# A change to a kernel

A Trainium2 kernel in raw Bass. Each change is traced through the code before it is run; then its result is given, and at the end why.

## The inputs

From the reference program:

~~~python
D_MODEL = 1024
BATCH = 1
SEQ = 512
DEPTH = 2
CHUNK = 64
N_MIXERS = 4
Q_BLOCK = 128
EPS = 1e-6
SUBLN_EPS = 1e-5
NEG = -1e30
N_BUCKETS = 32
MAX_DISTANCE = 128
N_ATT_HEADS = 8
DA_HEADS = N_ATT_HEADS
DA_DIM = D_MODEL // (2 * DA_HEADS)
DA_VDIM = 2 * DA_DIM
CONV_WIDTH = 31
SA_HEADS = N_ATT_HEADS
SA_DIM = D_MODEL // SA_HEADS
SA_LATENT = 256
IDX_HEADS = 8
IDX_DIM = 64
TOPK_MAX = 256
SA_QBLOCK = 64
SA_IN = D_MODEL + SA_LATENT + IDX_HEADS * IDX_DIM + IDX_DIM + IDX_HEADS
SG_CHUNK = 128
SG_WIDTH = 2 * D_MODEL
SG_GROUPS = 8
FFN_DIM = 2816
FFN_CONV = 3
kernel_name = "hybrid_streaming_interleaved_trunk"
~~~

The reference program's inputs, by name, type and shape:

~~~text
x: float32 [1, 512, 1024]
c: float32 [1, 1024]
rel_table: float32 [32, 8]
ada_w: float32 [2, 1024, 6144]
ada_b: float32 [2, 6144]
norm_g: float32 [2, 2, 1024]
final_g: float32 [1024]
da_w_in: float32 [1, 1024, 3072]
da_lam: float32 [1, 4, 64]
da_subln_g: float32 [1, 128]
da_w_out: float32 [1, 1024, 1024]
cv_w_pw1: float32 [1, 1024, 2048]
cv_b_pw1: float32 [1, 2048]
cv_w_dw: float32 [1, 31, 1024]
cv_b_dw: float32 [1, 1024]
cv_ln_g: float32 [1, 1024]
cv_ln_b: float32 [1, 1024]
cv_w_pw2: float32 [1, 1024, 1024]
cv_b_pw2: float32 [1, 1024]
sa_w_in: float32 [0, 1024, 1864]
sa_kv_g: float32 [0, 256]
sa_w_uk: float32 [0, 256, 8, 128]
sa_w_uv: float32 [0, 256, 8, 128]
sa_w_out: float32 [0, 1024, 1024]
sg_w_in: float32 [0, 1024, 4096]
sg_b_in: float32 [0, 4096]
sg_ln_g: float32 [0, 2048]
sg_ln_b: float32 [0, 2048]
sg_w_s: float32 [0, 8, 128, 128]
sg_b_s: float32 [0, 8, 128]
sg_w_out: float32 [0, 2048, 1024]
sg_b_out: float32 [0, 1024]
ff_w_up: float32 [2, 1024, 5632]
ff_w_dw: float32 [2, 3, 5632]
ff_b_dw: float32 [2, 5632]
ff_w_down: float32 [2, 2816, 1024]
~~~

## The kernel

This version passes the check below. Parts that the changes do not touch are left out, as marked.

~~~python
from contextlib import ExitStack
from math import exp
import numpy as np
import concourse.bass as bass
from concourse import mybir
F32 = mybir.dt.float32
F32R = mybir.dt.float32r
ALU = mybir.AluOpType
ACT = mybir.ActivationFunctionType
P = 128
D = 1024
S = 512
# ... lines 13 to 63 left out
SHIFT = (0, 24, 48, 72)
GATE = (16, 40, 64, 88)
HI_AT = (0, 2 * DK, 3 * DK, 5 * DK)
POOL_TAPS, PE_TAPS = 7, 5
MORE_PE_TAPS = {6: 2, 7: 5}
def pe_taps_of(t):
    return PE_TAPS + MORE_PE_TAPS.get(t, 0)
PRODS = POOL_TAPS
SHIFT_TILES = 3
class Count:
    def __init__(self):
        self.start, self.step, self.i, self.n = 0, 0, 0, 0
    def body(self, i):
        self.i, self.n = i, 0
    def loop(self, step):
        self.start, self.n, self.step = self.start + self.n, 0, step
    def tick(self):
        self.n += 1
        return 1
    def now(self, back=0):
        v = self.start + self.n - back
        return v + self.i * self.step if self.step else v
    def end_loop(self, bodies):
        assert self.n == self.step, (self.n, self.step)
        self.start += bodies * self.step
        self.step, self.i, self.n = 0, 0, 0
def trunk(nc, w_tiles, ada_w, params, x_in, consts, table, lam, scratch, out):
    with ExitStack() as ctx:
        cursor = [(nc.sbuf_base + 63) // 64 * 64]
        def at(name, shape, dtype, offset):
            return nc.alloc_sbuf_tensor_at(name, shape, dtype, offset=offset)
        offset_of = {}
        def sb(name, shape, dtype=F32):
            t = at(name, shape, dtype, cursor[0])
            offset_of[name] = cursor[0]
            cursor[0] += (4 * int(np.prod(shape[1:])) + 63) // 64 * 64
            return t
        def sem(name):
            return ctx.enter_context(nc.semaphore(name))
        x = sb("x", [P, DK, S])
        prm = sb("prm", [P, PARAM_COLS])
        mod = sb("mod", [P, 96])
        gain = sb("gain", [P, 4, DK])
        small = sb("small", [P, 64])
        cact = sb("cact", [P, DK])
# ... lines 109 to 114 stand in the diff
        end = cursor[0]
        w_raw = sb("w_raw", [P, 2, DK, P])
        w_hi = sb("w_hi", [P, 6, DK, P], F32R)
        w_lo = sb("w_lo", [P, 6, DK, P], F32R)
        h_base = cursor[0]
        h_hi = sb("h_hi", [P, DK, S], F32R)
        h_lo = sb("h_lo", [P, DK, S], F32R)
        pad_g = sb("pad_g", [P, S + 2])
        pad_v = sb("pad_v", [P, S + 2])
        tmp0 = sb("tmp0", [P, S])
        tmp1 = sb("tmp1", [P, S])
        rms = sb("rms", [P, S])
        tmps = (tmp0, tmp1)
        taps_g = (tmp0[:], pad_g[:, 2:S + 2])
        taps_v = (tmp1[:], pad_v[:, 2:S + 2])
        assert cursor[0] <= nc.sbuf_usable_end, (cursor[0], nc.sbuf_usable_end)
        cursor[0] = big
        qk = {}
        qk_base = cursor[0]
        for n in ("q_hi", "q_lo", "k_hi", "k_lo"):
            qk[n] = sb(n, [P, 2, S], F32R)
        q_hi, q_lo, k_hi, k_lo = (qk[n] for n in ("q_hi", "q_lo", "k_hi", "k_lo"))
        v_t = sb("v_t", [P, S])
        v_hi = sb("v_hi", [P, QT, P], F32R)
        v_lo = sb("v_lo", [P, QT, P], F32R)
        bias = sb("bias", [P, HEADS, S])
        z = sb("z", [P, 2 * P * TRI[QT]])
        pt_hi = sb("pt_hi", [P, QT, S], F32R)
        pt_lo = sb("pt_lo", [P, QT, S], F32R)
        ada_buf = sb("ada_buf", [P, 2, 2, S])
        o_base = cursor[0]
        o_t = sb("o_t", [P, HEADS, S])
# ... lines 147 to 152 stand in the diff
        o_at = o_base + 4 * (RELS_PAD + 2 * P)
        v_even = at("v_even", [P, S], F32, offset_of["v_hi"])
        v_odd = at("v_odd", [P, S], F32, offset_of["v_lo"])
        tab = at("tab", [N_BUCKETS, HEADS], F32, o_at)
        rel_rows = at("rel_rows", [HEADS, RELS_PAD], F32, o_at + 64)
        lam_t = at("lam_t", [P, 4, HD], F32, o_at + 64 + 4 * RELS_PAD)
        lam_p = at("lam_p", [P, 2, HD], F32, o_at + 64 + 4 * RELS_PAD + 16 * HD)
        first_sums = (acc[:], v_t[:], v_even[:], v_odd[:])
        piece_bytes = 4 * 2 * S
        homes_of_pieces = [offset_of["ada_buf"] + piece_bytes * n for n in range(2)]
        homes_of_pieces += [offset_of[t] + piece_bytes * (2 + n) for t in ("h_hi", "h_lo") for n in range(2)]
        homes_of_pieces += [qk_base + piece_bytes * n for n in range(4)]
        homes_of_pieces += [offset_of["z"] + piece_bytes * n for n in range(6)]
        ada_first = [at(f"ada_first{p}", [P, 2, S], F32, o) for p, o in enumerate(homes_of_pieces)]
        a_lo_at = offset_of["a_lo"]
        ada_mid = at("ada_mid", [P, 2, 2, S], F32, a_lo_at + 4 * S * 2 * MID)
        acc_mid = at("acc_mid", [P, S], F32, a_lo_at + 4 * S * (2 * MID + 4))
        ada_late = at("ada_late", [P, 4, 2, S], F32, h_base)
        acc_late = at("acc_late", [P, LATE, S], F32, h_base + 4 * 2 * S * 4)
        cursor[0] = big
        u_pad = sb("u_pad", [P, 2, TAPS - 1 + S])
        y = sb("y", [P, DK, S])
        acc_p = sb("acc_p", [P, 2, S])
        prod = sb("prod", [P, PRODS, S])
        sig = sb("sig", [P, S])
        diag = sb("diag", [P, 2, pe_taps_of(DK - 1), P])
        delta = sb("delta", [P, S])
        rstd = sb("rstd", [P, S])
        dev_sq = sb("dev_sq", [P, DK, S])
        assert cursor[0] <= end
        psum = ctx.enter_context(nc.psum_tensor("psum", [P, 8, S], F32))
        SC, PT, OB = 3, 5, 7
        FIRST_TURNS, FIRST_SQ, FIRST_SUM, FIRST_OUT, TABLE_AT = (4, 5), 4, 5, 3, 6
        BIAS_AT = (6, 3, 6, 3, 6, 3, 6, 6)
        WARM = 3
        def turn(n, m):
            return psum[:, 4 + m % 3] if n else psum[:, FIRST_TURNS[m % 2]]
        ACC_B, ACC_A, TAPS_PE, SHIFT_AT = 4, 5, 6, 7
        SUM_AT, SQ_AT = 0, 1
        DELTA_AT, RSTD_AT, SILU_AT = 4, 5, 6
        params_in, consts_in = sem("params_in"), sem("consts_in")
        x_landed = [sem(f"x_landed{n}") for n in range(4)]
        raw_landed = [sem("raw_landed0"), sem("raw_landed1")]
        ada_first_landed = [sem(f"ada_first_landed{n}") for n in range(16)]
        lam_in, first_sum = sem("lam_in"), sem("first_sum")
        ada_landed = [sem(f"ada_landed{n}") for n in range(2)]
        ada_mid_landed = [sem(f"ada_mid_landed{n}") for n in range(2)]
        ada_late_landed = [sem(f"ada_late_landed{n}") for n in range(4)]
        rel_out, rel_back, store = sem("rel_out"), sem("rel_back"), sem("store")
        ones_ready = sem("ones_ready")
        pool_mean = sem("pool_mean")
        mask_done = sem("mask_done")
        lo_done = sem("lo_done")
        bias_ready = sem("bias_ready")
        pool_conv = sem("pool_conv")
        hi_done = sem("hi_done")
        act_setup = sem("act_setup")
        sq_ready = sem("sq_ready")
        log_ready = sem("log_ready")
        rms_ready = sem("rms_ready")
        h_hi_ready = sem("h_hi_ready")
# ... lines 214 to 219 stand in the diff
        diag_ready = sem("diag_ready")
        delta_copied = sem("delta_copied")
        devsq_ready, ln_rstd, ln_silu = sem("devsq_ready"), sem("ln_rstd"), sem("ln_silu")
        used = sem("used")
        ada_mm = sem("ada_mm")
        q_done, k_done, sc_done, pt_done = sem("q_done"), sem("k_done"), sem("sc_done"), sem("pt_done")
        o_done, ms_done, ysum_mm, dsq_mm = sem("o_done"), sem("ms_done"), sem("ysum_mm"), sem("dsq_mm")
        dve_step = sem("dve_step")
        dve_setup = sem("dve_setup")
        ada_used = sem("ada_used")
        sq_added = sem("sq_added")
        t_ready, h_ready = sem("t_ready"), sem("h_ready")
        sc_read = sem("sc_read")
        pt_read = sem("pt_read")
        qk_lo, p_ready, o_normed = sem("qk_lo"), sem("p_ready"), sem("o_normed")
        x_done = sem("x_done")
        conv_g, taps_done, act_ready = sem("conv_g"), sem("taps_done"), sem("act_ready")
        gated = sem("gated")
        u_ready, y_ready = sem("u_ready"), sem("y_ready")
        delta_ready = sem("delta_ready")
        taps_mm = sem("taps_mm")
        shift_ready, dev_ready, var_ready, ln_t = sem("shift_ready"), sem("dev_ready"), sem("var_ready"), sem("ln_t")
        def col(name, n=0):
            if isinstance(n, int):
                return prm[:, PARAMS[name] + n:PARAMS[name] + n + 1]
            return prm[:, bass.ds(n + PARAMS[name], 1)]
        def mcol(n):
            return mod[:, n:n + 1] if isinstance(n, int) else mod[:, bass.ds(n, 1)]
        def tile_of(t, n):
            return t[:, n, :] if isinstance(n, int) else t[:, bass.ds(n, 1), :].rearrange("p o s -> p (o s)")
        def f(t):
            return t.bitcast(F32)
        def lin(i, base, step):
            return base + step * i if isinstance(i, int) else i * step + base
        def piece(t, n):
            return t[n] if isinstance(n, int) else t[bass.ds(n, 1)].rearrange("o p n -> p (o n)")
        EPS5, NEG_LAM, SUB_G, EPS6, LSUM, LEXP, TABLE = 0, 1, 2, 3, 4, 6, 50
        GATE_COL = 40
        NM, SM, RS = 8, 16, 24
        def sm(n, k=1):
            return small[:, n:n + k]
        def slot_of(ph, i, l):
            pg = ph.per_group
            if ph is OUT and isinstance(i, int) and i == 1 and l < 2:
                return 2 + 3 * l
# ... lines 265 to 379 left out
        def _(pool):
            nc.gpsimd.memset(ones[:], 1.0).then_inc(ones_ready, 1)
            def lo_tile(ph, i, l):
# ... lines 383 to 385 left out
                nc.gpsimd.tensor_tensor(w_lo[:, slot, 0:k], w_raw[:, (ph.tile + l) % 2, 0:k],
                                        f(w_hi[:, slot, 0:k]), ALU.subtract).then_inc(lo_done, 1)
# ... lines 388 to 440 left out
            for m in range(DK // 2, DK):
                nc.gpsimd.tensor_tensor(y[:, m], y[:, m], delta[:], ALU.subtract).then_inc(pool_mean, 1)
# ... lines 443 to 449 left out
        def _(act):
# ... lines 451 to 453 left out
            def split_tile(ph, i, l):
# ... lines 455 to 458 left out
                nc.scalar.activation(w_hi[:, slot, 0:k], w_raw[:, t % 2, 0:k], ACT.Copy).then_inc(hi_done, 1)
# ... lines 460 to 465 left out
            def load_table(function):
                nc.scalar.activation(sm(TABLE), ones[:, 0:1], function)
            def inverse_rms(n):
                act.wait_ge(sq_added, DK * (n + 1))
                nc.scalar.activation(rms[:], psum[:, OB], ACT.Ln, bias=sm(EPS6), scale=1.0 / D).then_inc(log_ready, 1)
                act.wait_ge(log_ready, n + 1 if n < 3 else n + 2)
                nc.scalar.activation(psum[:, OB], rms[:], ACT.Exp, scale=-0.5).then_inc(rms_ready, 1)
            for m in range(DK):
                act.wait_ge(x_landed[m // 2], 16)
                if m >= 3:
                    act.wait_ge(sq_added, m - 1)
                nc.scalar.activation(tmps[m % 2][:] if m else psum[:, FIRST_SQ], x[:, m], ACT.Square)\
                  .then_inc(sq_ready, 1)
            act.wait_ge(first_sum, 1)
            act.wait_ge(dve_step, 2)
            nc.scalar.activation(rms[:], psum[:, OB], ACT.Ln, bias=sm(EPS6), scale=1.0 / D).then_inc(log_ready, 1)
            act.wait_ge(log_ready, 1)
            nc.scalar.activation(psum[:, OB], rms[:], ACT.Exp, scale=-0.5).then_inc(rms_ready, 1)
            for l in range(2):
                split_tile(HEAD, 0, l)
            def hi_of_h(n, m):
                act.wait_ge(t_ready, 8 * n + m + 1)
                nc.scalar.activation(h_hi[:, m], turn(n, m), ACT.Identity,
                                     bias=mod[:, SHIFT[n] + m:SHIFT[n] + m + 1]).then_inc(h_hi_ready, 1)
            def rel_rows_out():
                act.wait_ge(pt_done, 1)
                nc.scalar.activation(rel_rows[:, 0:S], psum[0:HEADS, TABLE_AT, :], ACT.Copy).then_inc(pt_read, 1)
                act.wait_ge(pt_done, 2)
                nc.scalar.activation(rel_rows[:, S:RELS_PAD], psum[0:HEADS, 2, 0:RELS_PAD - S], ACT.Copy)\
                  .then_inc(pt_read, 1)
                act.wait_ge(pt_read, 2)
                act.dma_start(scratch, rel_rows[:]).then_inc(rel_out, 16)
            def bias_turned(h):
                act.wait_ge(pt_done, 3 + h)
                nc.scalar.activation(bias[:, h], psum[:, BIAS_AT[h]], ACT.Copy).then_inc(pt_read, 1)
            hi_of_h(0, 0)
            split_tile(HEAD, 0, 2)
            hi_of_h(0, 1)
            rel_rows_out()
            for m in range(2, DK // 2):
                hi_of_h(0, m)
            act.wait_ge(dve_setup, 1)
            nc.scalar.activation(sm(LEXP, 2), sm(LSUM, 2), ACT.Exp).then_inc(ms_read, 1)
            bias_turned(0)
            for m in range(DK // 2, DK):
                hi_of_h(0, m)
                bias_turned(m - DK // 2 + 1)
                if m == DK // 2 + 1:
                    split_tile(HEAD, 0, 3)
            split_tile(HEAD, 0, 4)
            def norm_act(n, then=None):
                inverse_rms(n)
                if n == 4:
                    return
                for m in range(DK):
                    hi_of_h(n, m)
                    if m == 2:
                        slots_free(then, 0, 1)
                    if m in (2, 4):
                        split_tile(then, 0, then.per_group + (m - 2) // 2)
            def qk_hi_of(it, c, par):
                act.wait_ge(q_done, lin(it, c + 1, 2))
                nc.scalar.activation(q_hi[:, par], psum[:, 0], ACT.Copy, scale=HD ** -0.5).then_inc(qk_hi, 1)
                act.wait_ge(k_done, lin(it, c + 1, 2))
                nc.scalar.activation(k_hi[:, par], psum[:, 1], ACT.Copy).then_inc(qk_hi, 1)
            qk_hi_of(0, 0, 0)
            for h in range(5, HEADS):
                bias_turned(h)
            split_tile(HEAD, 0, 5)
            def copy_v(it, c):
                act.wait_ge(used, lin(it, c + 1, 2))
                nc.scalar.activation(v_t[:], psum[:, 2], ACT.Copy).then_inc(v_copied, 1)
            def o_high(m):
                act.wait_ge(o_normed, m + 2)
                nc.scalar.activation(h_hi[:, m], o_t[:, m], ACT.Copy).then_inc(h_hi_ready, 1)
            def attend_act(it, c, splits, next_qk, highs=False):
                def exp_of(i, mp):
                    act.wait_ge(sc_read, lin(it, SC0 + 8 * c + 2 * i + mp + 1, 16))
                    if mp and i:
                        act.wait_ge(p_ready, lin(it, 4 * c + i, 8))
                    to = psum[:, OB, 0:P * (i + 1)] if mp else z_of(i, mp)
                    nc.scalar.activation(to, z_of(i, mp), ACT.Exp, bias=sm(NM + 2 * i + mp), scale=-1.0,
                                         accum_out=sm(SM + 2 * i + mp)).then_inc(exps, 1)
                def pt_hi_of(i):
                    act.wait_ge(pt_done, lin(it, PT0 + 5 * c + 2 + i, 10))
                    nc.scalar.activation(pt_hi[:, 0:i + 1, P * i:P * (i + 1)],
                                         psum[:, PT + (i + 1) % 2, 0:P * (i + 1)].rearrange("p (j q) -> p j q", q=P),
                                         ACT.Copy).then_inc(pt_hi_done, 1)
                def high(m):
                    if highs and m + EARLY < HEADS - 1:
                        o_high(m + EARLY)
                splits = list(splits)
                exp_of(0, 0)
                exp_of(0, 1)
                high(0)
                act.wait_ge(pt_done, lin(it, PT0 + 5 * c + 1, 10))
                nc.scalar.activation(v_hi[:].rearrange("p j d -> p (j d)"), psum[:, PT],
                                     ACT.Copy).then_inc(v_hi_done, 1)
                high(1)
                if splits:
                    split_tile(*splits.pop(0))
                exp_of(1, 0)
                exp_of(1, 1)
                high(2)
                pt_hi_of(0)
                high(3)
                if splits:
                    split_tile(*splits.pop(0))
                exp_of(2, 0)
                exp_of(2, 1)
                high(4)
                pt_hi_of(1)
                high(5)
                exp_of(3, 0)
                exp_of(3, 1)
                high(6)
                if splits:
                    split_tile(*splits.pop(0))
                pt_hi_of(2)
                if next_qk:
                    qk_hi_of(*next_qk)
                pt_hi_of(3)
                if highs:
                    for l in range(2):
                        split_tile(OUT, 1, l)
# ... lines 591 to 597 stand in the diff
                    o_high(m)
                load_table(ACT.Ln)
                act.wait_ge(ms_done, lin(it, c + 1, 2))
                nc.scalar.activation(o_sq[:], psum[:, OB], ACT.Ln, bias=sm(EPS5),
                                     scale=1.0 / (2 * HD)).then_inc(ms_read, 1)
                act.wait_ge(ms_read, lin(it, c + 2, 2))
                nc.scalar.activation(o_sq[:], o_sq[:], ACT.Exp, scale=-0.5).then_inc(o_inv, 1)
            copy_v(0, 0)
            with act.Fori(0, 3) as it:
                attend_act(it, 0, [(HEAD_FROM_2, it, j) for j in range(3)], (it, 1, 1))
                attend_act(it, 1, [(HEAD_FROM_2, it, 3 + j) for j in range(3)], (it + 1, 0, 0))
            attend_act(3, 0, [(OUT, 0, 0), (OUT, 0, 1)], (3, 1, 1))
            attend_act(3, 1, [(OUT, 0, 2), (OUT, 0, 3)], None, highs=True)
            o_high(HEADS - 1)
            def squares(i, c, base, per_group):
                for j in range(per_group):
                    n = per_group * c + j
                    act.wait_ge(x_done, lin(i, base + n + 1, 2 * per_group))
                    act.wait_ge(sq_added, lin(i, base + DK + n - 1, 2 * per_group))
                    nc.scalar.activation(tmps[n % 2][:], tile_of(x, lin(i, n, 2 * per_group)),
                                         ACT.Square).then_inc(sq_ready, 1)
            def residual_phase(ph, then, base, per_group):
                if ph.bodies == 2:
                    for c in range(2):
                        squares(0, c, base, per_group)
                        if ph is not OUT or c:
                            split_group(ph, 1, c)
                else:
                    with act.Fori(0, ph.bodies - 1) as i:
                        for c in range(2):
                            squares(i, c, base, per_group)
                            split_group(ph, i + 1, c)
                for c in range(2):
                    if c:
                        load_table(ACT.Ln)
                    squares(ph.bodies - 1, c, base, per_group)
                    if then and c == 0:
                        split_group(then, 0, 0)
            def up_phase(ph, then, layer):
                def group(i, c, nxt):
                    w = [col("ff", lin(i, 8 * (FM * layer + c) + n, 16)) for n in range(8)]
                    m = lin(i, c, 2)
                    act.wait_ge(used, lin(i, ph.group + c + 1, 2))
                    if not (isinstance(i, int) and i == 0):
                        act.wait_ge(act_ready, lin(i, FM * layer + c - 1, 2))
# ... lines 643 to 652 left out
                    nc.scalar.activation(tile_of(a_hi, m), psum[:, 2 * c], ACT.Copy).then_inc(a_hi_done, 1)
# ... lines 654 to 669 left out
            def conv_group(i, c, nxt, beside=()):
# ... lines 671 to 678 left out
                for n in range(pe_taps_of(2 * i + c) if isinstance(i, int) else PE_TAPS):
                    nc.scalar.activation(diag[:, c, n], ident[:], ACT.Copy,
# ... lines 681 to 683 left out
                for n in range(POOL_TAPS):
# ... lines 685 to 691 left out
                    else:
                        nc.scalar.activation(prod[:, b % PRODS], u_pad[:, c, n:n + S], ACT.Copy,
# ... lines 694 to 702 left out
            def dev_square(n):
# ... lines 704 to 708 left out
                nc.scalar.activation(dev_sq[:, n], y[:, m], ACT.Square).then_inc(devsq_ready, 1)
# ... lines 710 to 717 left out
            nc.scalar.activation(psum[:, DELTA_AT], delta[:], ACT.Copy).then_inc(delta_copied, 1)
# ... lines 719 to 723 left out
            for m in range(DK):
# ... lines 725 to 730 left out
                nc.scalar.activation(h_hi[:, m], at_, ACT.Copy).then_inc(h_hi_ready, 1)
# ... lines 732 to 737 left out
        def _(pe):
# ... lines 739 to 744 left out
            def ada_product(bank, *totals, at_=0):
                for j in range(at_, at_ + 4):
                    for n, total in enumerate(totals):
                        last = nc.tensor.matmul(psum[:, bank, j:j + 1], total[:, P * (j - at_):P * (j - at_ + 1)], ones[:, 0:1],
                                                start=(n == 0), stop=(n == len(totals) - 1))
                last.then_inc(ada_mm, 1)
            def square_sum(n, last):
                first = DK * (n + 1) - last
                pe.wait_ge(sq_added, first)
                nc.tensor.matmul(psum[:, OB], ones[:], rms[:], start=True, stop=False)
                for m in range(DK - last, DK):
                    pe.wait_ge(sq_ready, DK * n + m + 1)
                    nc.tensor.matmul(psum[:, OB], ones[:], tmps[m % 2][:], start=False,
                                     stop=(m == DK - 1)).then_inc(sq_added, 1)
            def keep_warm(n):
                with pe.Fori(0, n):
                    nc.tensor.matmul(psum[:, WARM, 0:P], ones[:], ones[:], start=True, stop=True)
# ... lines 762 to 776 left out
            def first_product(ch):
                pe.wait_ge(ada_used, 8 * (ch + 1))
                for j in range(4):
                    last = nc.tensor.matmul(first_to(ch + ch // 3, j), first_sums[ch][:, P * j:P * (j + 1)],
                                            ones[:, 0:1], start=ch >= 2, stop=True)
# ... lines 782 to 789 left out
            def stay_warm(n, bank=TABLE_AT):
                with pe.Fori(0, n):
                    nc.tensor.matmul(psum[:, bank, 0:P], ones[:], ones[:], start=True, stop=True)
            pe.wait_ge(ones_ready, 1)
# ... lines 794 to 797 left out
            nc.tensor.matmul(psum[:, OB], ones[:], rms[:], start=True, stop=True).then_inc(first_sum, 1)
# ... lines 799 to 821 left out
            weights_ready(HEAD, 0, 0, 2)
            first_qk(0)
            first_qk(1)
            weights_ready(HEAD, 0, 0, 3)
            pe.wait_ge(pt_read, 2)
            first_v(0)
            first_v(1)
            for k in range(2, 4):
                first_qk(k)
                first_v(k)
            last_parts()
            first_product(2)
            turn_bias(0)
            first_product(3)
            for h in (1, 2):
                turn_bias(h)
            for k in range(4, DK):
                first_qk(k)
                if k < DK - 1:
                    turn_bias(k - 1)
            for k in range(4, DK):
                first_v(k)
                if k in (4, 6):
                    turn_bias(4 + k // 2)
            pe.wait_ge(consts_in, 48)
            def head_products(it, c, steps, base=0):
                h = lin(it, c + base, 2)
                ph, cc = HEAD, (c + base) % 2
                i2 = it if base + c < 2 else it + 1
                weights_ready(ph, i2, cc, 2)
                pe.wait_ge(qk_lo, lin(it, 2 * (c + base), 4))
                for k in range(DK):
                    q_last = mm3(psum[:, 0], 3 * cc, k, h_hi[:, k], h_lo[:, k], k == 0, k == DK - 1)
                    if k == DK - 1:
                        q_last.then_inc(q_done, 1)
                    k_last = mm3(psum[:, 1], 3 * cc + 1, k, h_hi[:, k], h_lo[:, k], k == 0, k == DK - 1)
                    if k == DK - 1:
                        k_last.then_inc(k_done, 1)
                    for step in steps.get(k, ()):
                        step()
                weights_ready(ph, i2, cc, 3)
                pe.wait_ge(v_copied, h)
                for k in range(DK):
                    v_last = mm3(psum[:, 2], 3 * cc + 2, k, h_hi[:, k], h_lo[:, k], k == 0, k == DK - 1)
                    if k == DK - 1:
                        v_last.then_inc(used, 1)
                    for step in steps.get(DK + k, ()):
                        step()
            def attention_steps(it, c):
                def scores(i):
                    w = P * (i + 1)
                    if i == 0:
                        pe.wait_ge(qk_lo, lin(it, 2 * c + 2, 4))
                    for mp in range(2):
                        pe.wait_ge(sc_read, lin(it, SC0 + 8 * c + 2 * i + mp - 1, 16))
                        rows = slice(HD * mp, HD * (mp + 1))
                        q = [t[rows, c, P * i:P * (i + 1)] for t in (q_hi, q_lo)]
                        k = [t[rows, c, 0:w] for t in (k_hi, k_lo)]
                        dst = psum[:, SC + mp, 0:w]
                        nc.tensor.matmul(dst, q[0], k[0], start=True, stop=False)
                        nc.tensor.matmul(dst, q[0], k[1], start=False, stop=False)
                        nc.tensor.matmul(dst, q[1], k[0], start=False, stop=True).then_inc(sc_done, 1)
                def entry_free(e):
                    pe.wait_ge(pt_read, lin(it, PT0 + 6 * c + e - 1, 12))
                def turn_v():
                    pe.wait_ge(v_copied, lin(it, c + 1, 2))
                    entry_free(0)
                    for j in range(QT):
                        last = nc.tensor.transpose(psum[:, PT, P * j:P * (j + 1)], v_t[:, P * j:P * (j + 1)], ident[:])
                    last.then_inc(pt_done, 1)
                def turn_p(i):
                    pe.wait_ge(p_ready, lin(it, 4 * c + i + 1, 8))
                    entry_free(1 + i)
                    for j in range(i + 1):
                        last = nc.tensor.transpose(psum[:, PT + (i + 1) % 2, P * j:P * (j + 1)],
                                                   z_of(i, 0)[:, P * j:P * (j + 1)], ident[:])
                    last.then_inc(pt_done, 1)
                def output():
                    pe.wait_ge(pt_read, lin(it, PT0 + 6 * c + 5, 12))
                    pe.wait_ge(ms_read, lin(it, c + 1, 2))
                    for j in range(QT):
                        dst = psum[:, OB, P * j:S]
                        nc.tensor.matmul(dst, v_hi[:, j], pt_hi[:, j, P * j:S], start=(j == 0), stop=False)
                        nc.tensor.matmul(dst, v_hi[:, j], pt_lo[:, j, P * j:S], start=False, stop=False)
                        last = nc.tensor.matmul(dst, v_lo[:, j], pt_hi[:, j, P * j:S], start=False, stop=(j == QT - 1))
                    last.then_inc(o_done, 1)
                def ada():
                    pe.wait_ge(ada_used, lin(it, 8 * (CH0 + c + 1), 16))
# ... lines 910 to 917 stand in the diff
            with pe.Fori(0, 3) as it:
                head_products(it, 0, attention_steps(it, 0), base=1)
                head_products(it, 1, attention_steps(it, 1), base=1)
            head_products(3, 0, attention_steps(3, 0), base=1)
            def out_chunk(c, k):
                if k == 0:
                    weights_ready(OUT, 0, c, 2)
                pe.wait_ge(h_ready, DK + k + 1)
                for j in range(2):
                    last = mm3(psum[:, 2 * c + j], 3 * c + j, k, h_hi[:, k], h_lo[:, k], k == 0, k == DK - 1)
                if k == DK - 1:
                    last.then_inc(used, 1)
            pe.wait_ge(qk_lo, 2 * HEADS)
            chunks = {0: ((0, 0),), 1: ((0, 1),), 2: ((0, 2),), 3: ((0, 3),), 5: ((0, 4),), 7: ((0, 5), (0, 6)),
                      10: ((1, 0), (1, 1)), 12: ((1, 2),), 14: (), 15: tuple((1, k) for k in range(3, 7))}
            for gap, steps in sorted(attention_steps(3, 1).items()):
                for step in steps if gap != 14 else ():
                    step()
                for c, k in chunks[gap]:
                    if (c, k) == (1, 0):
                        pe.wait_ge(sc_read, SC0 + 8 * HEADS)
                    out_chunk(c, k)
            for c in range(2):
                out_chunk(c, DK - 1)
            attention_steps(3, 1)[14][0]()
            def pair(ph, i, c, ready=None, beside=()):
                weights_ready(ph, i, c, 2)
                for k in range(DK):
                    if ready is not None:
                        pe.wait_ge(h_ready, ready + k + 1)
                    for j in range(2):
                        last = mm3(psum[:, 2 * c + j], slot_of(ph, i, 2 * c + j), k, h_hi[:, k], h_lo[:, k],
                                   k == 0, k == DK - 1)
                    if k == DK // 2 - 1:
                        for step in beside:
                            step()
                last.then_inc(used, 1)
            def pairs(ph, ready, bank_sem, bank_at, bank_step):
                for c in range(2):
                    if ready is not None:
                        pair(ph, 0, c, ready)
                if ph.bodies == 2:
                    for c in range(2):
                        pe.wait_ge(bank_sem, bank_at + bank_step * (c + 1))
                        pair(ph, 1, c)
# ... lines 963 to 1023 left out
            def shift_sum(m):
                pe.wait_ge(y_ready, m + 3)
                last = nc.tensor.matmul(psum[:, SHIFT_AT], ones[:], y[:, m], start=(m == 0),
# ... lines 1027 to 1029 left out
            def dev_sums(n):
# ... lines 1031 to 1035 left out
                if m >= SHIFT_TILES:
                    last = nc.tensor.matmul(psum[:, SUM_AT], ones[:], y[:, m], start=(n == 0), stop=(n == DK - 1))
# ... lines 1038 to 1041 left out
                nc.tensor.matmul(psum[:, SQ_AT], ones[:], dev_sq[:, n], start=(n == 0),
# ... lines 1043 to 1070 left out
        def _(dve):
# ... lines 1072 to 1082 left out
            def add_squares(n, buf):
                dve.wait_ge(sq_ready, n)
                V.tensor_tensor(rms[:], rms[:], tmps[buf][:], ALU.add).then_inc(sq_added, 1)
# ... lines 1086 to 1094 left out
            def first_squares():
                for m in range(1, DK):
# ... lines 1097 to 1099 left out
                    V.tensor_tensor(rms[:] if m == DK - 1 else psum[:, FIRST_SQ], psum[:, FIRST_SQ], tmps[m % 2][:],
# ... lines 1101 to 1142 left out
            def norm_tiles(n, lo, hi):
                for m in range(lo, hi + 1):
                    if m < hi:
                        if m >= (3 if n else 2):
                            dve.wait_ge(h_ready, HI_AT[n] + m - (2 if n else 1))
                        V.scalar_tensor_tensor(out=turn(n, m), in0=x[:, m], scalar=gain[:, n, m:m + 1],
                                               in1=psum[:, OB],
                                               op0=ALU.mult, op1=ALU.mult).then_inc(t_ready, 1)
                    if m > lo:
# ... lines 1152 to 1154 left out
                        V.scalar_tensor_tensor(out=h_lo[:, m - 1], in0=turn(n, m - 1),
                                               scalar=mod[:, SHIFT[n] + m - 1:SHIFT[n] + m],
                                               in1=f(h_hi[:, m - 1]), op0=ALU.add, op1=ALU.subtract)\
# ... lines 1158 to 1174 left out
            V.tensor_tensor(sm(NEG_LAM), sm(LEXP + 1), sm(LEXP), ALU.subtract).then_inc(dve_step, own.tick())
            dve.wait_ge(dve_step, own.now())
            V.tensor_scalar(sm(NEG_LAM), sm(NEG_LAM), -LAMBDA_INIT, None, ALU.add).then_inc(dve_step, own.tick())
            def norm(n):
# ... lines 1179 to 1184 left out
                for m in range(DK):
                    V.scalar_tensor_tensor(out=x[:, m], in0=x[:, m], scalar=col("final_g", m),
                                           in1=psum[:, OB], op0=ALU.mult, op1=ALU.mult).then_inc(t_ready, 1)
            def qk_lo_of(it, c, par):
                dve.wait_ge(qk_hi, lin(it, 2 * c + 1, 4))
                V.scalar_tensor_tensor(out=q_lo[:, par], in0=psum[:, 0], scalar=HD ** -0.5, in1=f(q_hi[:, par]),
                                       op0=ALU.mult, op1=ALU.subtract).then_inc(qk_lo, 1)
                dve.wait_ge(qk_hi, lin(it, 2 * c + 2, 4))
                V.tensor_tensor(k_lo[:, par], psum[:, 1], f(k_hi[:, par]), ALU.subtract).then_inc(qk_lo, 1)
# ... lines 1194 to 1204 left out
            def o_low(m):
                dve.wait_ge(h_hi_ready, DK + m + 1)
                V.tensor_tensor(h_lo[:, m], o_t[:, m], f(h_hi[:, m]), ALU.subtract).then_inc(h_ready, 1)
            def attend(it, c, next_qk, lows=False):
                def mix(i):
# ... lines 1210 to 1212 left out
                    e1 = psum[:, OB, 0:P * (i + 1)]
# ... lines 1214 to 1218 left out
                def pt_lo_of(i):
                    dve.wait_ge(pt_hi_done, lin(it, 4 * c + i + 1, 8))
                    cols = slice(P * i, P * (i + 1))
                    V.tensor_tensor(pt_lo[:, 0:i + 1, cols],
                                    psum[:, PT + (i + 1) % 2, 0:P * (i + 1)].rearrange("p (j q) -> p j q", q=P),
                                    f(pt_hi[:, 0:i + 1, cols]), ALU.subtract).then_inc(pt_read, 1)
                def ada(n):
                    dve.wait_ge(ada_landed[n % 2], lin(it, 16 * (2 * c + n // 2 + 1), 64))
                    for kk in range(2):
                        ada_part(ada_buf[:, n % 2, kk], 2 * n + kk, acc[:],
                                 lin(it, 8 * (CH0 + c) + 2 * n + kk, 16))
                def low(m):
                    if lows and m + EARLY < HEADS - 1:
                        o_low(m + EARLY)
                low(0)
                logits(it, c, 1)
                low(1)
                dve.wait_ge(v_hi_done, lin(it, c + 1, 2))
                V.tensor_tensor(v_lo[:].rearrange("p j d -> p (j d)"), psum[:, PT],
                                f(v_hi[:].rearrange("p j d -> p (j d)")), ALU.subtract).then_inc(pt_read, 1)
                mix(0)
                logits(it, c, 2)
                low(2)
                mix(1)
                pt_lo_of(0)
                ada(0)
                logits(it, c, 3)
                low(3)
                mix(2)
                pt_lo_of(1)
                low(4)
                low(5)
                ada(1)
                mix(3)
                pt_lo_of(2)
                low(6)
                if next_qk:
                    qk_lo_of(*next_qk)
                pt_lo_of(3)
                ada(2)
                def rest_of_ada():
                    ada(3)
                    dve.wait_ge(ada_mm, lin(it, CH0 + c + 1, 2))
                    ch4 = lin(it, 4 * (CH0 + c), 8)
                    to = mod[:, ch4:ch4 + 4] if isinstance(it, int) else mod[:, bass.ds(ch4, 4)]
                    b4 = lin(it, PARAMS["ada_b"] + 4 * (CH0 + c), 8)
                    ab = prm[:, b4:b4 + 4] if isinstance(it, int) else prm[:, bass.ds(b4, 4)]
# ... lines 1266 to 1271 stand in the diff
                    o_low(m)
                dve.wait_ge(o_copied, lin(it, c + 1, 2))
                dve.wait_ge(o_inv, lin(it, c + 1, 2))
                o_g = tile_of(o_t, lin(it, c, 2))
                V.scalar_tensor_tensor(out=o_g, in0=o_g, scalar=sm(SUB_G), in1=o_sq[:],
                                       op0=ALU.mult, op1=ALU.mult).then_inc(o_normed, 1)
                if lows:
                    o_low(HEADS - 1)
                    rest_of_ada()
            logits(0, 0, 0)
            own.loop(24)
            with dve.Fori(0, 3) as it:
                own.body(it)
                attend(it, 0, (it, 1, 1))
                attend(it, 1, (it + 1, 0, 0))
            own.end_loop(3)
            attend(3, 0, (3, 1, 1))
            attend(3, 1, None, lows=True)
            def clear_sum(n):
                dve.wait_ge(t_ready, DK * n)
                V.memset(rms[:], 0.0).then_inc(dve_step, own.tick())
                dve.wait_ge(dve_step, own.now())
            def add_group(i, c, base, per_group):
                for j in range(per_group):
                    n = per_group * c + j
                    dve.wait_ge(sq_added, lin(i, base + DK + n, 2 * per_group))
                    add_squares(lin(i, base + DK + n + 1, 2 * per_group), n % 2)
            def residual(i, c, ph, base, per_group, gate, last=False):
                dve.wait_ge(used, lin(i, ph.group + c + 1, 2))
                for j in range(per_group):
                    n = per_group * c + j
                    xt = tile_of(x, lin(i, n, 2 * per_group))
                    V.scalar_tensor_tensor(out=xt, in0=psum[:, 2 * c + j], scalar=mcol(lin(i, gate + n, 2 * per_group)),
                                           in1=xt, op0=ALU.mult, op1=ALU.add).then_inc(x_done, 1)
                if not last:
                    add_group(i, c, base, per_group)
            def ada_piece(buf, total, n, first_at):
                for kk in range(2):
                    ada_part(buf[:, kk], 2 * n + kk, total[:], first_at + (2 * n + kk))
            def mid_pieces(i, c):
                for n in (2 * c, 2 * c + 1):
                    dve.wait_ge(ada_mid_landed[n % 2], lin(i, 16 * (c + 1), 32))
                    ada_piece(ada_mid[:, n % 2], acc_mid, n, lin(i, 8 * MID_CH, 8))
            def mid_out(n):
# ... lines 1316 to 1327 left out
            def up(layer):
                def group(i, c):
# ... lines 1330 to 1348 left out
                    V.tensor_tensor(tile_of(a_lo, m), psum[:, 2 * c], f(tile_of(a_hi, m)), ALU.subtract)\
# ... lines 1350 to 1418 left out
            def conv(t):
# ... lines 1420 to 1434 left out
                if shifted:
                    V.scalar_tensor_tensor(out=psum[:, ACC_B], in0=u_pad[:, c, TAPS - 2:TAPS - 2 + S],
                                           scalar=w[TAPS - 2], in1=psum[:, SHIFT_AT], op0=ALU.mult,
                                           op1=ALU.subtract).then_inc(dve_step, own.tick())
# ... lines 1439 to 1441 left out
                if shifted:
                    m = t - DK // 2
                    dve.wait_ge(y_ready, m + 3)
                    V.tensor_tensor(y[:, m], y[:, m], psum[:, SHIFT_AT], ALU.subtract).then_inc(dev_ready, 1)
# ... lines 1446 to 1467 left out
            V.scalar_tensor_tensor(out=rstd[:], in0=psum[:, SQ_AT], scalar=1.0 / D, in1=rstd[:],
                                   op0=ALU.mult, op1=ALU.subtract).then_inc(var_ready, 1)
            dve.wait_ge(delta_copied, 1)
            for m in range(DK // 2):
                V.tensor_tensor(y[:, m], y[:, m], psum[:, DELTA_AT], ALU.subtract).then_inc(dve_step, own.tick())
            dve.wait_ge(ln_rstd, 1)
            dve.wait_ge(dve_step, own.now())
            for m in range(DK + 1):
# ... lines 1476 to 1480 left out
                if m:
                    dve.wait_ge(h_hi_ready, 4 * DK + m)
                    V.tensor_tensor(h_lo[:, m - 1], psum[:, SILU_AT + (m - 1) % 2], f(h_hi[:, m - 1]), ALU.subtract)\
# ... lines 1484 to 1511 left out
def kernel(**inputs):
# ... lines 1513 to 1521 left out
    def down_tiles(w):
        t = np.zeros((DK, 3, P, D), np.float32)
        whole = tiles(w, list(range(DK)))
        at = 0
        for j, k in enumerate(DOWN_K):
            t[:, j, :, 0:k * P] = whole[:, :, at:at + k * P]
            at += k * P
# ... lines 1529 to 1557 left out
~~~

## The check

Each version is built for the chip and then run in the instruction-level simulator with its race detector on. The run must end, and the outputs must be finite and agree with the reference within bounds. A version can fail by a data race, a semaphore race, a deadlock, NaN or inf, wrong values, a read of memory that it has not written, or a refusal by the build. The simulator fills memory that was never written with NaN and refuses most reads of bytes that still belong to an earlier tile.

## Change 1, to the kernel above

~~~diff
--- before.py
+++ after.py
@@ -109,6 +109,7 @@
         gated_bias = sb("gated_bias", [P, DK])
         ident = sb("ident", [P, P])
         ones = sb("ones", [P, P])
+        ones_r = at("ones_r", [P, P], F32R, offset_of["ones"])
         big = cursor[0]
         a_hi = sb("a_hi", [P, FM, S], F32R)
         a_lo = sb("a_lo", [P, FM, S], F32R)
@@ -147,6 +148,8 @@
         assert cursor[0] <= end
         acc = at("acc", [P, S], F32, offset_of["pad_g"])
         o_sq = at("o_sq", [P, S], F32, offset_of["pad_v"])
+        sq_hi = at("sq_hi", [P, S], F32R, offset_of["pad_v"])
+        sq_lo = at("sq_lo", [P, S], F32R, offset_of["rms"])
         tables = at("tables", [P, RELS_PAD + 2 * P], F32, o_base)
         onehot, flip, mask = (tables[0:N_BUCKETS, 0:RELS_PAD], tables[:, RELS_PAD:RELS_PAD + P],
                               tables[:, RELS_PAD + P:RELS_PAD + 2 * P])
@@ -214,6 +217,7 @@
         qk_hi, v_copied, v_hi_done = sem("qk_hi"), sem("v_copied"), sem("v_hi_done")
         exps = sem("exps")
         pt_hi_done = sem("pt_hi_done")
+        sq_hi_done, sq_lo_done = sem("sq_hi_done"), sem("sq_lo_done")
         o_copied, o_squared, ms_read, o_inv = sem("o_copied"), sem("o_squared"), sem("ms_read"), sem("o_inv")
         pad_ready, silu_done, a_hi_done = sem("pad_ready"), sem("silu_done"), sem("a_hi_done")
         sig_ready, prod_ready = sem("sig_ready"), sem("prod_ready")
@@ -591,7 +595,9 @@
                 act.wait_ge(o_done, lin(it, c + 1, 2))
                 nc.scalar.activation(tile_of(o_t, lin(it, c, 2)), psum[:, OB], ACT.Copy).then_inc(o_copied, 1)
                 act.wait_ge(o_normed, lin(it, c + 1, 2))
-                nc.scalar.activation(o_sq[:], psum[:, OB], ACT.Square).then_inc(o_squared, 1)
+                nc.scalar.activation(psum[:, OB], psum[:, OB], ACT.Square).then_inc(o_squared, 1)
+                act.wait_ge(o_squared, lin(it, c + 1, 2))
+                nc.scalar.activation(sq_hi[:], psum[:, OB], ACT.Copy).then_inc(sq_hi_done, 1)
                 if next_qk:
                     copy_v(it, c + 1)
                 for m in range(EARLY if isinstance(it, int) and c == 0 else 0):
@@ -910,8 +916,9 @@
                     entry_free(5)
                     ada_product(PT + 1, acc[:])
                 def mean_square():
-                    pe.wait_ge(o_squared, lin(it, c + 1, 2))
-                    nc.tensor.matmul(psum[:, OB], ones[:], o_sq[:], start=True, stop=True).then_inc(ms_done, 1)
+                    pe.wait_ge(sq_lo_done, lin(it, c + 1, 2))
+                    nc.tensor.matmul(psum[:, OB], ones_r[:], sq_hi[:], start=True, stop=False)
+                    nc.tensor.matmul(psum[:, OB], ones_r[:], sq_lo[:], start=False, stop=True).then_inc(ms_done, 1)
                 return {0: (lambda: scores(0),), 1: (turn_v, lambda: scores(1)), 2: (lambda: scores(2),),
                         3: (lambda: scores(3), lambda: turn_p(0)), 5: (lambda: turn_p(1),), 7: (lambda: turn_p(2),),
                         10: (lambda: turn_p(3),), 12: (output,), 14: (ada,), 15: (mean_square,)}
@@ -1266,6 +1273,8 @@
                     V.tensor_tensor(to, psum[:, PT + 1, 0:4], ab, ALU.add).then_inc(pt_read, 1)
                 if not lows:
                     rest_of_ada()
+                dve.wait_ge(sq_hi_done, lin(it, c + 1, 2))
+                V.tensor_tensor(sq_lo[:], psum[:, OB], f(sq_hi[:]), ALU.subtract).then_inc(sq_lo_done, 1)
                 if next_qk:
                     logits(it, c + 1, 0)
                 for m in range(EARLY if isinstance(it, int) and c == 0 else 0):
~~~

### Trace

1. Hunks in the diff's order.
 - `ones_r`: F32R [128,128] name on the bytes of `ones`; no space added.
 - `sq_hi` (F32R [128,512], 2048 bytes) on `pad_v`, where `o_sq` already lies. `sq_lo` (same size) on `rms`.
 - Two new semaphores, `sq_hi_done` and `sq_lo_done`.
 - ScalarE: Square now goes from bank 7 (`OB`) back into bank 7. A wait on `o_squared` follows, then a Copy into `sq_hi`.
 - TensorE: one fp32 matmul becomes two F32R matmuls into bank 7, gated by `sq_lo_done`.
 - VectorE: `sq_lo` = bank 7 minus `sq_hi`, after `sq_hi_done`.

2. Counts. Heads run as `it` = 0..2 with c = 0,1, then (3,0) and (3,1). `lin(it, c + 1, 2)` gives 1,2 on the first trip, 3,4 in the middle, 5,6 on the last loop trip, then 7,8. Each head increments `o_squared`, `sq_hi_done` and `sq_lo_done` once, so head h (from 0) waits for h+1. Each semaphore has one incrementing engine. No wait can be met by a different increment.

3. Bank 7 within one head. TensorE `output()` ends with `o_done`. ScalarE waits for it and copies bank 7 to `o_t`, then squares bank 7 in place. It waits `o_squared` >= h+1, so the Copy to `sq_hi` reads finished squares. VectorE waits `sq_hi_done` before reading bank 7. TensorE waits `sq_lo_done` before its `start=True` write. At that moment VectorE's read is finished, and ScalarE's reads finished before it. ScalarE then does `copy_v` (bank 2), `o_high` (SBUF) and `load_table`, and returns to bank 7 only after `ms_done`. TensorE's neighbouring `ada` uses bank 6. No two engines meet in bank 7.

4. Is ScalarE's o_t Copy ordered before the in-place Square overwrites bank 7? Between them stands `act.wait_ge(o_normed, lin(it, c + 1, 2))`. That count is reached by the previous head, since `o_high(m)` needs `m + 2` for head m. So it does not wait for this Copy, and `o_copied` is not waited on by ScalarE. Only the queue orders the two. The Trainium skill's PSUM page calls ScalarE's queue strict FIFO, and both instructions stream the same 512 columns in the same order. The Copy reads column j before the Square, started later, reaches it. The ScalarE page does say back-to-back ACTIVATEs overlap by about 93 ns, so completion of the first is not established. This is a write after a read on one engine, with no stale value to be had. However, the passing code does take such a wait in `norm_tiles`: VectorE waits on its own `h_ready` before rewriting a turn bank. A detector that ignores queue order might report this pair, so it remains the most exposed spot.

5. `sq_hi` and `o_sq` share `pad_v`. Head 0: the bytes are first written by the Copy at the place in the schedule where Square formerly wrote them, with the same preceding `o_normed` wait. Head h: the last reader of the old `o_sq` is VectorE's multiply of head h-1, which increments `o_normed`, and ScalarE has waited for that. Then TensorE reads `sq_hi`, `ms_done` rises, and ScalarE's Ln overwrites the bytes as `o_sq` after `act.wait_ge(ms_done, ...)`. Both matmuls precede that increment, and matmuls complete in program order. Ordered.

6. `sq_lo` on `rms`. Before attention, `rms` is read by TensorE for `first_sum` and by ScalarE's Exp, which feeds `rms_ready`. The first norm needs that result, and head 0's products need the norm. Between heads, VectorE rewrites `sq_lo` for head h after waiting `o_inv` of head h-1, which ScalarE raises after `ms_done`. After head 7, VectorE's `clear_sum` can come only after `o_inv` >= 8, so the memset does not overtake TensorE's read. `ada_late` starts at `h_base` and `acc_late` 16384 bytes above it. The value of `LATE` is left out, but `rms` has the same bytes as before and `acc_late` is not shown active during the heads.

7. Deadlock? In the loop, VectorE's `rest_of_ada()` waits `ada_mm`, and TensorE issues `ada` at gap 14, before `mean_square` at 15. VectorE then reaches `sq_lo`, and ScalarE has produced `sq_hi` from `output` at gap 12 without needing VectorE's new instruction. `copy_v(it, c + 1)` needs `used`, which TensorE raises at gap 15 before running that gap's step. For (3,1), TensorE postpones gap 14 until after `mean_square`. VectorE has `lows=True`, so it skips `rest_of_ada()` before `sq_lo` and runs it at the end. The orders agree on all three engines.

8. Operand legality. VectorE's subtraction has one PSUM input and one SBUF input. ScalarE writes 4-byte data to PSUM. The moving operand is [128,512] and the stationary [128,128]; the output fills one bank. Both matmuls have F32R on both sides, `start=True` then `start=False`, so the second adds.

9. Who writes `ones_r`? No instruction writes it under that name. `nc.gpsimd.memset(ones[:], 1.0)` writes the bytes as F32, and TensorE waits `ones_ready` first. The value 1.0 needs no rounding in a reduced format. The other F32R operands printed are written through F32R names, so a builder demanding an F32R producer might object. The skill does not say that it does, and no printed line shows such a check.

10. Values. `sq_hi` is the rounded square and `sq_lo` the remainder, formed against the stored high part through `f(sq_hi[:])`. Their sum with exact ones keeps about the old precision. Ln still takes `scale=1.0 / (2 * HD)` of the same sum. Squares are finite and EPS5 keeps Ln positive.

11. Weighing. Counts, cross-engine order in bank 7, both aliases and the tail schedule close. Two risks remain: ScalarE's read then in-place write of bank 7, resting only on the FIFO queue and equal streaming order, and `ones_r` filled only under its F32 name. The riskiest new access is the in-place Square; later readers are closed by `act.wait_ge(o_squared, lin(it, c + 1, 2))` and `dve.wait_ge(sq_hi_done, ...)`, TensorE's overwrite by `pe.wait_ge(sq_lo_done, ...)`. The forecast is that the version should pass, with a race on bank 7 or a refusal of `ones_r` as the alternatives.

Verdict before the run: it passes the check (chance of passing: 60 in 100).

### Result

The version read memory that it had not written, or went out of bounds.

~~~text
RuntimeError: Attempt to read data for sbuf tensor ones_r_58 (id: 15) accessed memory that's potentially conflicting with
  - ones_57 (line 94, 
~~~

## Trying a fix

Step 9 found `ones_r` unwritten under its own name: `ones_r_58` (id: 15) read bytes owned by `ones_57` (line 94; the message is cut there). A repair must write `ones_r` itself. `tmp0` is likely idle during attention and costs no space. `sq_hi` and `sq_lo` have their own writers.

~~~diff
--- before.py
+++ after.py
@@ -110,5 +110,4 @@
         ident = sb("ident", [P, P])
         ones = sb("ones", [P, P])
-        ones_r = at("ones_r", [P, P], F32R, offset_of["ones"])
         big = cursor[0]
         a_hi = sb("a_hi", [P, FM, S], F32R)
@@ -151,4 +150,5 @@
         sq_hi = at("sq_hi", [P, S], F32R, offset_of["pad_v"])
         sq_lo = at("sq_lo", [P, S], F32R, offset_of["rms"])
+        ones_r = at("ones_r", [P, P], F32R, offset_of["tmp0"])
         tables = at("tables", [P, RELS_PAD + 2 * P], F32, o_base)
         onehot, flip, mask = (tables[0:N_BUCKETS, 0:RELS_PAD], tables[:, RELS_PAD:RELS_PAD + P],
@@ -219,4 +219,5 @@
         pt_hi_done = sem("pt_hi_done")
         sq_hi_done, sq_lo_done = sem("sq_hi_done"), sem("sq_lo_done")
+        ones_r_ready = sem("ones_r_ready")
         o_copied, o_squared, ms_read, o_inv = sem("o_copied"), sem("o_squared"), sem("ms_read"), sem("o_inv")
         pad_ready, silu_done, a_hi_done = sem("pad_ready"), sem("silu_done"), sem("a_hi_done")
@@ -482,4 +483,5 @@
                   .then_inc(sq_ready, 1)
             act.wait_ge(first_sum, 1)
+            nc.scalar.activation(ones_r[:], ones[:], ACT.Copy).then_inc(ones_r_ready, 1)
             act.wait_ge(dve_step, 2)
             nc.scalar.activation(rms[:], psum[:, OB], ACT.Ln, bias=sm(EPS6), scale=1.0 / D).then_inc(log_ready, 1)
@@ -851,4 +853,5 @@
                     turn_bias(4 + k // 2)
             pe.wait_ge(consts_in, 48)
+            pe.wait_ge(ones_r_ready, 1)
             def head_products(it, c, steps, base=0):
                 h = lin(it, c + base, 2)
~~~

ScalarE writes `ones_r` after `first_sum`, when the first squares in `tmp0` are likely consumed, and TensorE waits `ones_r_ready` before the heads. ScalarE next squares into `tmp0` after `ms_done` reached 8. No space is added. The remaining risks are a left-out user of `tmp0`, and the in-place Square of step 4, which a race report may still name. A pass is more likely than not. Chance of passing: 72 in 100.

The patched version failed with a data race.

~~~text
RaceCondition: Single-core race (core 0)
READ(ones_r_87) without proper synchronization with prior op WRITE(tmp0_67) which is Pool instruction #26, but this READ is only synchronized with Pool instructions through #23.
Prior Instruction I-919 :  PL TensorCopy out=[dt.float32@tmp0_67_set:[[512, 128], [1, 512]]] in=[dt.float32@bias_77_set:R[Pool_tmp_928][[4096, 128], [1, 512]]]  update:S[bias_ready]++1
Current Instruction I-3221 :  PE Matmult wait:S[sq_lo_done]>=R[PE_tmp_3046] out=[dt.float32@psum_set+3584:[[4096, 128], [1, 512]]] in=[dt.float32r@sq_hi_85_set:[[512, 128], [1, 512]], dt.float32r@ones_r_87_set:[[128, 128], [1, 128]]] start_tensor_calc=True stop_tensor_calc=False tile_size=(128, 128) tile_position=(0, 0) 
~~~

### A second try, on top of the first

The ownership message is gone; the placement fell short. `tmp0` is not idle: Pool instruction #26 (I-919, TensorCopy) copies 512 columns of `bias` into `tmp0_67` and increments `bias_ready`. TensorE's Matmult I-3221 then reads `ones_r_87` on those bytes, synchronized with Pool only through #23. A wait would not help, as the copy replaces the ones. The first patch's line placing `ones_r` at `offset_of["tmp0"]` set this off. The attention tensors leave no gap either: with 4 blocks of 128 they take 90112 bytes, as much as `a_hi` and `a_lo` (22 tiles of 2048 bytes each). `ones_r` therefore needs 512 bytes of its own, allocated before `big`, where no phase reuses them. `sq_hi` and `sq_lo` keep their places; the message names neither as racing.

~~~diff
--- before.py
+++ after.py
@@ -110,4 +110,5 @@
         ident = sb("ident", [P, P])
         ones = sb("ones", [P, P])
+        ones_r = sb("ones_r", [P, P], F32R)
         big = cursor[0]
         a_hi = sb("a_hi", [P, FM, S], F32R)
@@ -150,5 +151,4 @@
         sq_hi = at("sq_hi", [P, S], F32R, offset_of["pad_v"])
         sq_lo = at("sq_lo", [P, S], F32R, offset_of["rms"])
-        ones_r = at("ones_r", [P, P], F32R, offset_of["tmp0"])
         tables = at("tables", [P, RELS_PAD + 2 * P], F32, o_base)
         onehot, flip, mask = (tables[0:N_BUCKETS, 0:RELS_PAD], tables[:, RELS_PAD:RELS_PAD + P],
~~~

Nothing else now writes the bytes of `ones_r`; ScalarE's Copy and TensorE's wait stay. The new risk is space. Outside `prm` the allocations sum to 208896 bytes before this change, against about 212992 usable, so `prm`, the base offset and the added 512 bytes must fit in 4096. `PARAM_COLS` is left out; a few hundred columns would fit. The race detector reached this matmul without naming the in-place Square, which favours a pass. Chance of passing: 73 in 100.

The patched version passed the check.

The run confirms `ones_r` on bytes of its own, filled by ScalarE; no chip ran it. That removes the read which the check refused, at the price of the change's zero space cost: 512 bytes per partition. On a chip the first version's code already shows no harm, so the mend answers the check's rule. "`tmp0` is likely idle during attention" was a guess at left-out lines, and false: Pool copies `bias` there. "A repair must write `ones_r` itself" is unproven, since no run tried reading `ones` through a bitcast.

## Why change 1 failed

The rule that decides the case stands in the check's own statement: the simulator refuses most reads of bytes that still belong to an earlier tile. Ownership goes by the name that wrote them, so equal contents do not matter. Before the change, `mean_square` read `ones[:]`, the same name that `nc.gpsimd.memset(ones[:], 1.0)` had written.

On a chip the code shows no harm, though it was not run there. The memset completes before TensorE passes `pe.wait_ge(ones_ready, 1)`, F32R is also 4 bytes wide, since `f(t)` bitcasts it to F32, and 1.0 loses nothing in rounding. The objection is the checker's.

The trace in hindsight. Step 9 went wrong. It asked the right question, "Who writes `ones_r`?", and answered "No instruction writes it under that name", but then tested only whether a builder might demand an F32R producer. Ordering by `ones_ready` and the value 1.0 do not answer an ownership rule. Comparing with steps 5 and 6 would have shown the difference: `sq_hi` and `sq_lo` also share bytes, yet each is written under its own name before TensorE reads it. Step 11 carried the error on: it kept "`ones_r` filled only under its F32 name" as a risk, but only in step 9's sense of a builder's objection, and still forecast a pass.

The pair that step 4 called most exposed, ScalarE's Copy from bank 7 and then its Square into bank 7, also stands in the patched version, which drew no report. The head numbers in step 2 and the gap order in step 7 hold on a recount.

To carry over. When a change places a new SBUF tensor name on another tensor's bytes, find, for each read under the new name that this simulator checks, a write under the new name that covers the bytes read and comes before it, with no write under another name in between; matching contents and a semaphore on the old name's writer do not satisfy this simulator.
